# A change to a kernel

A Trainium2 kernel in raw Bass. Each change is traced through the code before it is run; then its result is given, and at the end why.

## The inputs

From the reference program:

~~~python
D_MODEL = 1024
BATCH = 1
SEQ = 1024
DEPTH = 2
DEC_BATCH = 8
DEC_SEQ = 4
PAST_LEN = 256
PAGE_SIZE = 128
N_A_LAYERS = DEPTH // 2
N_B_LAYERS = DEPTH - N_A_LAYERS
D_RNN = D_MODEL
N_LRU_BLOCKS = 8
LRU_BLOCK = D_RNN // N_LRU_BLOCKS
LRU_C = 8.0
CONV_A_WIDTH = 4
N_HEADS = 16
HEAD_DIM = D_MODEL // N_HEADS
D_FF = 3 * D_MODEL
CONV_F_WIDTH = 3
Q_BLOCK = 128
FORGET_BIAS_OFFSET = 3.0
RMS_EPS = 1e-6
kernel_name = "yoco_hawk_fox_convffn_step"
~~~

The reference program's inputs, by name, type and shape:

~~~text
x_prompt: float32 [1, 1024, 1024]
x_sample: float32 [8, 4, 1024]
cache_k: float32 [20, 128, 16, 64]
cache_v: float32 [20, 128, 16, 64]
cache_logf: float32 [20, 128, 16]
state_lru_h: float32 [1, 8, 1024]
state_lru_conv: float32 [1, 8, 3, 1024]
state_ffn_conv: float32 [2, 8, 2, 3072]
page_table: int32 [8, 2]
norm_a_g: float32 [1, 1024]
w_a_in: float32 [1, 1024, 2048]
conv_a_w: float32 [1, 4, 1024]
conv_a_b: float32 [1, 1024]
w_a_gate: float32 [1, 8, 128, 256]
b_a_gate: float32 [1, 8, 256]
lru_lambda: float32 [1, 1024]
w_a_out: float32 [1, 1024, 1024]
norm_f_g: float32 [2, 1024]
w_f_in: float32 [2, 1024, 6144]
conv_f_w: float32 [2, 3, 3072]
conv_f_b: float32 [2, 3072]
w_f_out: float32 [2, 3072, 1024]
norm_kv_g: float32 [1024]
w_kv: float32 [1024, 2064]
b_forget: float32 [16]
norm_b_g: float32 [1, 1024]
w_q: float32 [1, 1024, 1024]
w_o: float32 [1, 1024, 1024]
norm_out_g: float32 [1024]
~~~

## The kernel

This version passes the check below. Parts that the changes do not touch are left out, as marked.

~~~python
from contextlib import ExitStack
import numpy as np
import concourse.bass as bass
from concourse import mybir
F32 = mybir.dt.float32
F32R = mybir.dt.float32r
BF16 = mybir.dt.bfloat16
I32 = mybir.dt.int32
ALU = mybir.AluOpType
ACT = mybir.ActivationFunctionType
P = 128
D = 1024
KT = D // P
SEQ = 1024
DB, DS = 8, 4
NS = DB * DS
T = SEQ + NS
CH = T // 3
TAIL = SEQ - 2 * CH
NH, HD = 16, 64
NHP = NH // 2
# ... lines 22 to 25 left out
FSTEPS = DF // P // FT
FJ = 2 * FT + KT
NQB = SEQ // P
WA, WF = 4, 3
EPS = 1e-6
NEG = -3.0e38
SCALE = HD ** -0.5
DK = PAST + NS
# ... lines 34 to 40 stand in the diff
J_F1 = J_O + KT
J_END = J_F1 + FSTEPS * FJ
# ... lines 43 to 46 left out
def hybrid_step_kernel(nc, ins, outs):
    ctx = ExitStack()
    with ctx:
        base = (nc.sbuf_base + 31) // 32 * 32
        end = [base]
        def at(name, shape, dt, offset):
            return nc.alloc_sbuf_tensor_at(name, shape, dt, offset=offset)
        def region(floats):
            o = end[0]
            end[0] = o + (floats * 4 + 31) // 32 * 32
            assert end[0] <= nc.sbuf_usable_end, (end[0], nc.sbuf_usable_end)
            return o
# ... lines 59 to 66 stand in the diff
        YL = at("YL", [P, KT, T], F32R, o_y + 4 * KT * T)
        WR = at("WR", [P, 2, KT * P], F32, region(2 * KT * P))
        WH = at("WH", [P, 2, KT * P], F32R, region(2 * KT * P))
        WL = at("WL", [P, 2, KT * P], F32R, region(2 * KT * P))
        RS = at("RS", [P, T], F32, region(T))
        o_u = region(2 * T)
        U = at("U", [P, 2, T], F32, o_u)
        gains = at("gains", [P, 6, KT], F32, region(6 * KT))
        ones = at("ones", [P, P], F32, region(P))
# ... lines 76 to 81 stand in the diff
            words = int(np.prod(shape[1:]))
# ... lines 83 to 89 stand in the diff
        GI = at("GI", [P, 2, T], F32, o); o += 8 * T
        TM = at("TM", [P, 2, T], F32, o); o += 8 * T
        XCH = at("XCH", [P, T], F32R, o); o += 4 * T
# ... lines 93 to 101 stand in the diff
        clam = at("clam", [P, KT, 2], F32, o_s + 4 * 64)
# ... lines 103 to 109 stand in the diff
        FW = GW - (WF - 1)
        o = o_y + 8 * FT * T
# ... lines 112 to 121 left out
        VS = at("VS", [P, T], F32, o); o += 4 * T
# ... lines 123 to 157 left out
        psum = ctx.enter_context(nc.psum_tensor("psum", [P, 8, 512], F32))
        def acc(slot):
            return psum[:, 3 * slot:3 * slot + 3, 0:CH]
# ... lines 161 to 163 left out
        gain_ld, ones_ld, const_ld, gw_ld = sem("gain_ld"), sem("ones_ld"), sem("const_ld"), sem("gw_ld")
        x_ld = [sem(f"x_ld{n}") for n in range(KT)]
        raw_ld = [sem("raw_ld0"), sem("raw_ld1")]
        w_gained, w_hi, w_ready = sem("w_gained"), sem("w_hi"), sem("w_ready")
        job_done, acc_read = sem("job_done"), sem("acc_read")
        x_hi, x_lo, sq_done, sq_sum = sem("x_hi"), sem("x_lo"), sem("sq_done"), sem("sq_sum")
        ms_done, sqrt_done, rstd_ready = sem("ms_done"), sem("sqrt_done"), sem("rstd_ready")
        gw_hi, gw_lo, lam_step = sem("gw_hi"), sem("gw_lo"), sem("lam_step")
        a_pad, a_win, a_rows, a_conv = sem("a_pad"), sem("a_win"), sem("a_rows"), sem("a_conv")
        xc_done, xc_hi, xc_lo = sem("xc_done"), sem("xc_hi"), sem("xc_lo")
        gate_mm, gate_rd = sem("gate_mm"), sem("gate_rd")
# ... lines 175 to 180 stand in the diff
        f_c1, f_c2, f_c3, f_gelu = sem("f_c1"), sem("f_c2"), sem("f_c3"), sem("f_gelu")
        h_done, h_hi, h_lo, f_out = sem("h_done"), sem("h_hi"), sem("h_lo"), sem("f_out")
        b_const, fg_one, fg_step, fg_act = sem("b_const"), sem("fg_one"), sem("fg_step"), sem("fg_act")
        lf_ready, lf_out, nf_out = sem("lf_ready"), sem("lf_out"), sem("nf_out")
        lnt, lnx, df_mm, df_rd, qx_zero = sem("lnt"), sem("lnx"), sem("df_mm"), sem("df_rd"), sem("qx_zero")
        nf_ld, sel_ld, mask_ready = sem("nf_ld"), sem("sel_ld"), sem("mask_ready")
# ... lines 187 to 196 left out
        def wait(eng, s, v):
            if not isinstance(v, int) or v > 0:
                eng.wait_ge(s, v)
# ... lines 200 to 212 left out
        def load_weights(sp, src, first, per=0, step=0):
            first, per, step = fixed(first, per, step)
            J, par, (n, _) = first + per * step, first % 2, shape_of(first)
            wait(sp, w_ready, J - 1)
            sp.dma_start(WR[:, par, 0:n], src).then_inc(raw_ld[par], 16)
        def hi_weights(act, first, per=0, step=0):
            first, per, step = fixed(first, per, step)
            if first >= J_END:
                return
            J, par, (n, gained) = first + per * step, first % 2, shape_of(first)
            if gained:
                act.wait_ge(w_gained, J - J_FG + 1)
            else:
                act.wait_ge(raw_ld[par], 16 * (first // 2 + 1 + per // 2 * step))
            wait(act, job_done, J - 1)
            nc.scalar.activation(WH[:, par, 0:n], WR[:, par, 0:n], ACT.Copy).then_inc(w_hi, 1)
        def lo_weights(dve, first, per=0, step=0):
            first, per, step = fixed(first, per, step)
            if first >= J_END:
                return
            J, par, (n, _) = first + per * step, first % 2, shape_of(first)
            dve.wait_ge(w_hi, J + 1)
            nc.vector.tensor_tensor(WL[:, par, 0:n], WR[:, par, 0:n], WH[:, par, 0:n].bitcast(F32),
                                    ALU.subtract).then_inc(w_ready, 1)
        def k_step(k, slot, wslot, xh, xl, nk, m=P):
            wh = WH[:, wslot, k * m:(k + 1) * m]
            wl = WL[:, wslot, k * m:(k + 1) * m]
            for w, x, part in ((wh, xh, 0), (wh, xl, 1), (wl, xh, 2)):
                for c in range(3):
                    mm = nc.tensor.matmul(psum[0:m, 3 * slot + c, 0:CH], w, x[:, k, c * CH:(c + 1) * CH],
# ... lines 243 to 249 stand in the diff
            for k in range(nk):
                if before_k:
                    before_k(k)
# ... lines 253 to 258 stand in the diff
            return RS[:, :] if d == 0 else U[:, d % 2, :]
        def split_hi(act, p, d, ready, value, gain=None, split=True):
            act.wait_ge(ready, value)
            if split and gain is None:
                nc.scalar.activation(XH[:, d, :], X[:, d, :], ACT.Copy).then_inc(x_hi, 1)
            elif split:
# ... lines 265 to 271 stand in the diff
            if gain is None:
                ins_ = nc.vector.tensor_tensor(XL[:, d, :], X[:, d, :], XH[:, d, :].bitcast(F32), ALU.subtract)
            else:
                ins_ = nc.vector.scalar_tensor_tensor(XL[:, d, :], X[:, d, :], gains[:, gain, d:d + 1],
                                                      XH[:, d, :].bitcast(F32), ALU.mult, ALU.subtract)
            ins_.then_inc(x_lo, 1)
# ... lines 278 to 306 stand in the diff
            return x[:, start:start + DB * rows].rearrange("p (b r) -> p b r", r=rows)
        def scaled_in(dve, slot, buf, pad, rows):
# ... lines 309 to 313 left out
            return nc.vector.tensor_tensor(
                windows(buf, pad + SEQ, rows)[:, :, pad:rows],
                psum[:, 3 * slot + 2, TAIL:CH].rearrange("p (b r) -> p b r", r=DS),
# ... lines 317 to 340 stand in the diff
            for n in range(KT):
# ... lines 342 to 366 stand in the diff
            sp.wait_ge(a_out, 48)
            def ffn(L, step):
                first, fs = (J_F0, J_F1)[L], L * FSTEPS + step
                wait(sp, f_c3, 2 * FT * fs)
# ... lines 371 to 387 left out
            sp.wait_ge(job_done, J_FG)
            sp.wait_ge(f_out, 32 * FSTEPS)
            for dst, name in ((C0, "c0"), (C1, "c1"), (CN, "cn"), (DM, "dm"), (bfg, "bfg"),
# ... lines 391 to 403 stand in the diff
                        sp.dma_start(CC[:, b, g * PAGE:(g + 1) * PAGE],
# ... lines 405 to 447 left out
            for d in [3, 4, 0, 5, 6, 1, 7, 2]:
# ... lines 449 to 452 left out
                sp.dma_start(outs["y"][d], X[:, d, :]).then_inc(y_out, 16)
# ... lines 454 to 456 left out
            sp.wait_ge(v_out, 16 * NHP)
# ... lines 458 to 467 stand in the diff
                                      cst[:, n, :, :]).then_inc(a_win, 1)
# ... lines 469 to 490 stand in the diff
            def gain(first, per=0, t=0):
# ... lines 492 to 494 left out
                pool.wait_ge(raw_ld[par], 16 * (first // 2 + 1 + per // 2 * t))
                nc.gpsimd.tensor_tensor(w, w, g.unsqueeze(2).to_broadcast([P, KT, n // KT]),
                                        ALU.mult).then_inc(w_gained, 1)
# ... lines 498 to 500 left out
                add_square(pool, 2, d)
# ... lines 502 to 508 stand in the diff
            gain(J_QKV + 3)
# ... lines 510 to 514 left out
            sum_squares(pool, 3)
# ... lines 516 to 541 stand in the diff
                for c in range(3):
                    act.wait_ge(gate_mm, 3 * n + c + 1)
# ... lines 544 to 550 stand in the diff
                                     scale=clam[:, n, 1:2]).then_inc(tanh_done, 1)
                nc.scalar.activation(GR[:, n % 2, :], GR[:, n % 2, :], ACT.Exp,
                                     scale=clam[:, n, 0:1]).then_inc(a0_done, 1)
            def coefficients(n):
# ... lines 555 to 587 stand in the diff
                                     fst[:, f, :, :], ACT.Copy).then_inc(f_win, 1)
            def ffn(L, step, last):
                first = (J_F0, J_F1)[L]
# ... lines 591 to 695 left out
        def _(pe):
            def stream_ready(p):
                return lambda k: pe.wait_ge(x_lo, KT * p + k + 1)
            def gate_chunk(n, c):
                if c == 0:
# ... lines 701 to 707 stand in the diff
                    wh, wl = GWH[:, n, g * P:(g + 1) * P], GWL[:, n, g * P:(g + 1) * P]
                    nc.tensor.matmul(psum[:, 6 + g, 0:CH], wh, XCH[:, cols], start=True, stop=False)
# ... lines 710 to 726 stand in the diff
                    job(pe, first + j, FJ, step, XH, XL,
                        before_k=stream_ready(1 + 2 * L) if head and j == 0 else None)
# ... lines 729 to 740 left out
            mean_square(pe, 2)
# ... lines 742 to 748 stand in the diff
            pe.wait_ge(b_const, 16 * B_CONSTS)
# ... lines 750 to 870 left out
            for d in range(KT):
                job(pe, J_O + d, 0, 0, YH, YL, before_k=(lambda k: pe.wait_ge(o_lo, k + 1)) if d == 0 else None)
            ffn_layer(1)
            mean_square(pe, 4)
# ... lines 875 to 986 stand in the diff
                def hidden_lo(f):
                    dve.wait_ge(h_hi, L * FSTEPS * FT + f + 1 + FT * step)
                    nc.vector.tensor_tensor(FYL[:, f, :], U[:, f % 2, :], FYH[:, f, :].bitcast(F32),
                                            ALU.subtract).then_inc(h_lo, 1)
# ... lines 991 to 1166 left out
    first = np.where(t[:, None] <= keys[None, :], -1.0 / SCALE, 0.0)
# ... lines 1168 to 1170 left out
    own = (b[:, None] == b[None, :]) & (j[:, None] <= j[None, :])
# ... lines 1172 to 1183 left out
        "cvec": np.tile(np.array([[EPS, 1.0]], f), (P, 1)),
# ... lines 1185 to 1188 left out
def _tiles(w):
    k, m = w.shape
    return np.ascontiguousarray(w.reshape(k // P, P, m // P, P).transpose(2, 1, 0, 3)).reshape(m // P, P, -1)
# ... lines 1192 to 1194 left out
def kernel(x_prompt, x_sample, cache_k, cache_v, cache_logf, state_lru_h, state_lru_conv, state_ffn_conv,
# ... lines 1196 to 1203 left out
    w_in = a["w_a_in"][0]
# ... lines 1205 to 1208 left out
    order = [g * nft + FT * s + f for s in range(FSTEPS) for f in range(FT) for g in range(2)]
    arrays = {
# ... lines 1211 to 1217 stand in the diff
                                  _vec(a["lru_lambda"][0])[:, :, None]], axis=2)),
        "conv_state": c(_vec(a["state_lru_conv"][0]).transpose(0, 3, 1, 2)),
# ... lines 1220 to 1242 left out
    ins = {n: nc.dram_tensor(f"in_{n}", v.shape, mybir.dt.from_np(v.dtype), kind="ExternalInput").ap()
           for n, v in arrays.items()}
# ... lines 1245 to 1264 left out
~~~

## The check

Each version is built for the chip and then run in the instruction-level simulator with its race detector on. The run must end, and the outputs must be finite and agree with the reference within bounds. A version can fail by a data race, a semaphore race, a deadlock, NaN or inf, wrong values, a read of memory that it has not written, or a refusal by the build. The simulator fills memory that was never written with NaN and refuses most reads of bytes that still belong to an earlier tile.

## Change 1, to the kernel above

~~~diff
--- before.py
+++ after.py
@@ -34,7 +34,11 @@
 POOL_TILES = 3
 B_CONSTS = 6 + DB * NPG
 UNITS = 1 + 2 * NQB
-J_REC, J_BR, J_AOUT, J_F0 = 0, KT, 2 * KT, 3 * KT
+J_AOUT, J_F0 = 2 * KT, 3 * KT
+def rec_job(n):
+    return max(2 * n - 1, 0)
+def branch_job(n):
+    return min(2 * n + 2, J_AOUT - 1)
 J_FG = J_F0 + FSTEPS * FJ
 J_QKV = J_FG + 1
 J_O = J_QKV + 3 * NHP
@@ -59,8 +63,10 @@
         def sem(name):
             return ctx.enter_context(nc.semaphore(name))
         X = at("X", [P, KT, T], F32, region(KT * T))
-        XH = at("XH", [P, KT, T], F32R, region(KT * T))
-        XL = at("XL", [P, KT, T], F32R, region(KT * T))
+        o_x = region(2 * KT * T)
+        end_x = o_x + 8 * KT * T
+        XH = at("XH", [P, KT, T], F32R, o_x)
+        XL = at("XL", [P, KT, T], F32R, o_x + 4 * KT * T)
         o_y = region(2 * KT * T)
         end_y = o_y + 8 * KT * T
         YH = at("YH", [P, KT, T], F32R, o_y)
@@ -76,6 +82,7 @@
         ident = at("ident", [P, P], F32, region(P))
         cvec = at("cvec", [P, 2], F32, region(8))
         ptab = at("ptab", [1, DB * NPG], I32, region(16))
+        rcol = at("rcol", [P, 16], F32, region(16))
         o_c = region(800)
         o_s = region(488)
         def lay(o, name, shape, dt):
@@ -83,7 +90,7 @@
             return at(name, shape, dt, o), o + (4 * words + 31) // 32 * 32
         RW = SEQ + WA - 1 + DB * (DS + WA - 1)
         CW = RW - (WA - 1)
-        o = o_y
+        o = o_x
         RB, o_xc = lay(o, "RB", [P, 2, RW], F32)
         XC, o = lay(o_xc, "XC", [P, 2, RW], F32)
         GR = at("GR", [P, 2, T], F32, o); o += 8 * T
@@ -93,9 +100,9 @@
         XCL = at("XCL", [P, T], F32R, o); o += 4 * T
         GWH = at("GWH", [P, KT, 2 * P], F32R, o); o += 8 * KT * P
         GWL = at("GWL", [P, KT, 2 * P], F32R, o); o += 8 * KT * P
-        assert o <= end_y
-        GWR = at("GWR", [P, KT, 2 * P], F32, o_u)
-        hS = at("hS", [P, KT, DB, DS + 1], F32, o_xc)
+        assert o <= end_x
+        GWR = at("GWR", [P, KT, 2 * P], F32, o_xc)
+        SQ = [GR[:, 0, :], GR[:, 1, :], GI[:, 0, :], GI[:, 1, :], TM[:, 0, :], TM[:, 1, :], U[:, 0, :], U[:, 1, :]]
         aS = at("aS", [P, KT, DB, DS + 1], F32, o_c)
         bS = at("bS", [P, KT, DB, DS + 1], F32, o_c + 4 * 320)
         apar = at("apar", [P, KT, 8], F32, o_s)
@@ -103,7 +110,7 @@
         cst = at("cst", [P, KT, DB, WA - 1], F32, o_s + 4 * 80)
         cop = at("cop", [P, KT, WA - 1], F32, o_s + 4 * 272)
         cos = at("cos", [P, KT, DB, WA - 1], F32, o_s + 4 * 296)
-        hl = at("hl", [P, KT, 1 + DB], F32, o_s + 4 * 80)
+        hl = at("hl", [P, KT, 1 + DB], F32, o_c + 4 * 640)
         FYH = at("FYH", [P, FT, T], F32R, o_y)
         FYL = at("FYL", [P, FT, T], F32R, o_y + 4 * FT * T)
         GW = SEQ + WF - 1 + DB * (DS + WF - 1)
@@ -175,6 +182,8 @@
         tanh_done, a0_done, m_done, mm2_done = sem("tanh_done"), sem("a0_done"), sem("m_done"), sem("mm2_done")
         a_done, root_done, ix_done, b_done = sem("a_done"), sem("root_done"), sem("ix_done"), sem("b_done")
         scan_done, hs_done, h_dec = sem("scan_done"), sem("hs_done"), sem("h_dec")
+        sq_acc, root_ready, rc_ready, rs_t = sem("sq_acc"), sem("root_ready"), sem("rc_ready"), sem("rs_t")
+        rs_act, rs_dve, x_free = sem("rs_act"), sem("rs_dve"), sem("x_free")
         br_gelu, y_done, y_hi, y_lo = sem("br_gelu"), sem("y_done"), sem("y_hi"), sem("y_lo")
         a_out = sem("a_out")
         f_pad, f_par, f_win, f_rows = sem("f_pad"), sem("f_par"), sem("f_win"), sem("f_rows")
@@ -243,7 +252,7 @@
                                           start=(k == 0 and part == 0), stop=(k == nk - 1 and part == 2),
                                           skip_group_check=True)
             return mm
-        def job(pe, first, per, step, xh, xl, nk=KT, before_k=None, after_k=None, m=P):
+        def job(pe, first, per, step, xh, xl, nk=KT, before_k=None, after_k=None, m=P, freed=None):
             J, par = first + per * step, first % 2
             pe.wait_ge(w_ready, J + 1)
             wait(pe, acc_read, J - 1)
@@ -253,6 +262,8 @@
                 mm = k_step(k, par, par, xh, xl, nk, m)
                 if k == nk - 1:
                     mm.then_inc(job_done, 1)
+                elif freed is not None:
+                    mm.then_inc(freed, 1)
                 if after_k:
                     after_k(k)
         def square_to(d):
@@ -265,7 +276,7 @@
                 nc.scalar.activation(XH[:, d, :], X[:, d, :], ACT.Identity,
                                      scale=gains[:, gain, d:d + 1]).then_inc(x_hi, 1)
             if d >= 3:
-                act.wait_ge(sq_sum, 7 * p + d - 2)
+                act.wait_ge(sq_sum, 7 * (p - 1) + d - 2)
             nc.scalar.activation(square_to(d), X[:, d, :], ACT.Square).then_inc(sq_done, 1)
         def split_lo(dve, p, d, gain=None):
             dve.wait_ge(x_hi, KT * p + d + 1)
@@ -278,29 +289,29 @@
         def add_square(pool, p, d):
             pool.wait_ge(sq_done, KT * p + d + 1)
             if d >= 2:
-                pool.wait_ge(sq_sum, 7 * p + d - 1)
+                pool.wait_ge(sq_sum, 7 * (p - 1) + d - 1)
             nc.gpsimd.tensor_tensor(RS[:, :], RS[:, :], square_to(d), ALU.add).then_inc(sq_sum, 1)
         def sum_squares(pool, p):
             for d in range(1, KT):
                 add_square(pool, p, d)
         PIECES = [(6, 0, 512), (7, 512, SEQ), (6, SEQ, T)]
         def mean_square(pe, p):
-            pe.wait_ge(sq_sum, 7 * (p + 1))
+            pe.wait_ge(sq_sum, 7 * p)
             for c, (bank, a, b) in enumerate(PIECES):
                 if c == 2:
-                    pe.wait_ge(sqrt_done, 3 * p + 1)
+                    pe.wait_ge(sqrt_done, 3 * (p - 1) + 1)
                 nc.tensor.matmul(psum[:, bank, 0:b - a], ones[:, :], RS[:, a:b],
                                  start=True, stop=True).then_inc(ms_done, 1)
         def root(act, p):
             for c, (bank, a, b) in enumerate(PIECES):
-                act.wait_ge(ms_done, 3 * p + c + 1)
+                act.wait_ge(ms_done, 3 * (p - 1) + c + 1)
                 nc.scalar.activation(RS[:, a:b], psum[:, bank, 0:b - a], ACT.Sqrt,
                                      bias=cvec[:, 0:1]).then_inc(sqrt_done, 1)
         def inverse(dve, p):
             for c, (_, a, b) in enumerate(PIECES):
-                dve.wait_ge(sqrt_done, 3 * p + c + 1)
+                dve.wait_ge(sqrt_done, 3 * (p - 1) + c + 1)
                 nc.vector.reciprocal(RS[:, a:b], RS[:, a:b]).then_inc(rstd_ready, 1)
-            dve.wait_ge(rstd_ready, 3 * (p + 1))
+            dve.wait_ge(rstd_ready, 3 * p)
         def thirds(x):
             return x.rearrange("p (a b) -> p a b", a=3)
         def windows(x, start, rows):
@@ -317,24 +328,6 @@
                 RS[:, SEQ:T].rearrange("p (b r) -> p b r", r=DS), ALU.mult)
         def scaled(dve, slot, out):
             return nc.vector.tensor_tensor(thirds(out), acc(slot), thirds(RS[:, :]), ALU.mult)
-        def i_times_xc(pool, n):
-            pool.wait_ge(gate_rd, 6 * (n + 1))
-            nc.gpsimd.tensor_tensor(GI[:, n % 2, :], GI[:, n % 2, :], XC[:, n % 2, 0:T],
-                                    ALU.mult).then_inc(ix_done, 1)
-        def decay_of_state(pool, n):
-            pool.wait_ge(mm2_done, n + 1)
-            nc.gpsimd.tensor_scalar(aS[:, n, :, 1:], TM[:, n % 2, SEQ:T].rearrange("p (b r) -> p b r", r=DS),
-                                    -1.0, 1.0, ALU.mult, ALU.add).then_inc(a_done, 1)
-            nc.gpsimd.tensor_scalar(TM[:, n % 2, 0:SEQ], TM[:, n % 2, 0:SEQ], -1.0, 1.0,
-                                    ALU.mult, ALU.add).then_inc(a_done, 1)
-        def input_of_state(pool, n):
-            pool.wait_ge(root_done, n + 1)
-            pool.wait_ge(ix_done, n + 1)
-            nc.gpsimd.tensor_tensor(bS[:, n, :, 1:], GI[:, n % 2, SEQ:T].rearrange("p (b r) -> p b r", r=DS),
-                                    GR[:, n % 2, SEQ:T].rearrange("p (b r) -> p b r", r=DS),
-                                    ALU.mult).then_inc(b_done, 1)
-            nc.gpsimd.tensor_tensor(GI[:, n % 2, 0:SEQ], GI[:, n % 2, 0:SEQ], GR[:, n % 2, 0:SEQ],
-                                    ALU.mult).then_inc(b_done, 1)
         block = ctx.enter_context(nc.Block())
         @block.sync
         def _(sp):
@@ -342,25 +335,25 @@
                 sp.dma_start(X[:, n, :], ins["xT"][n]).then_inc(x_ld[n], 16)
                 if n == 0:
                     sp.dma_start(gains[:, :, :], ins["gains"]).then_inc(gain_ld, 16)
-                    sp.dma_start(ones[:, :], ins["ones"]).then_inc(ones_ld, 16)
-                    sp.dma_start(cvec[:, :], ins["cvec"]).then_inc(ones_ld, 16)
-                    load_weights(sp, ins["wa"][0], 0)
-            load_weights(sp, ins["wa"][1], 1)
+                if n < 2:
+                    load_weights(sp, ins["wa"][n], n)
+            sp.dma_start(ones[:, :], ins["ones"]).then_inc(ones_ld, 16)
+            sp.dma_start(ident[:, :], ins["ident"]).then_inc(ones_ld, 16)
+            sp.dma_start(cvec[:, :], ins["cvec"]).then_inc(ones_ld, 16)
             sp.dma_start(apar[:, :, :], ins["apar"]).then_inc(const_ld, 16)
             sp.dma_start(cst[:, :, :, :], ins["conv_state"]).then_inc(const_ld, 16)
             sp.dma_start(bS[:, :, :, :], ins["h0"]).then_inc(const_ld, 16)
-            sp.dma_start(ident[:, :], ins["ident"]).then_inc(const_ld, 16)
             sp.dma_start(ptab[:, :], ins["pages"]).then_inc(const_ld, 16)
-            sp.wait_ge(sq_sum, 7)
             sp.dma_start(GWR[:, :, :], ins["wg"]).then_inc(gw_ld, 16)
-            for J in range(2, J_F0):
+            for J in range(2, J_AOUT + 3):
                 load_weights(sp, ins["wa"][J], J)
-                n = J - 12
-                if 0 <= n < KT:
-                    sp.wait_ge(y_done, n + 1)
-                    sp.dma_start(X[:, n, :], ins["xT"][n]).then_inc(x_ld[n], 16)
+            for n in range(KT):
+                sp.wait_ge(y_lo, n + 1)
+                sp.dma_start(X[:, n, :], ins["xT"][n]).then_inc(x_ld[n], 16)
+                if n >= 3:
+                    load_weights(sp, ins["wa"][J_AOUT + n], J_AOUT + n)
             sp.wait_ge(a_rows, 2 * KT)
-            sp.wait_ge(h_dec, 3)
+            sp.wait_ge(h_dec, 2 * KT)
             sp.dma_start(outs["conv_p"], cop[:, :, :]).then_inc(a_out, 16)
             sp.dma_start(outs["conv_s"], cos[:, :, :, :]).then_inc(a_out, 16)
             sp.dma_start(outs["hlast"], hl[:, :, :]).then_inc(a_out, 16)
@@ -391,13 +384,13 @@
                               (maskF, "mask")):
                 sp.dma_start(dst[:, :], ins[name]).then_inc(b_const, 16)
             load_weights(sp, ins["wqkv"][0, 2], J_QKV + 2)
-            sp.wait_ge(const_ld, 80)
+            sp.wait_ge(const_ld, 64)
             page = [sp.value_load(ptab[0:1, j:j + 1], min_val=0, max_val=ins["clf"].shape[0] - 1)
                     for j in range(DB * NPG)]
             for b in range(DB):
                 for g in range(NPG):
                     sp.dma_start(LP[:, g, b, :], ins["clf"][page[NPG * b + g]]).then_inc(b_const, 16)
-            sp.wait_ge(sq_sum, 7 * 3)
+            sp.wait_ge(sq_sum, 7 * 2)
             def load_cache(name, hp):
                 for b in range(DB):
                     for g in range(NPG):
@@ -458,10 +451,10 @@
             sp.wait_ge(lf_out, 16)
         @block.gpsimd
         def _(pool):
+            nc.gpsimd.memset(rcol[:, :], 1.0).then_inc(a_pad, 1)
             nc.gpsimd.memset(RB[:, :, 0:WA - 1], 0.0).then_inc(a_pad, 1)
             nc.gpsimd.memset(aS[:, :, :, 0:1], 0.0).then_inc(a_pad, 1)
-            sum_squares(pool, 0)
-            pool.wait_ge(const_ld, 80)
+            pool.wait_ge(const_ld, 64)
             def conv_rows(n):
                 wait(pool, xc_done, 2 * (n - 1))
                 nc.gpsimd.tensor_copy(windows(RB[:, n % 2, :], WA - 1 + SEQ, DS + WA - 1)[:, :, 0:WA - 1],
@@ -469,22 +462,13 @@
             conv_rows(0)
             conv_rows(1)
             for n in range(KT):
-                pool.wait_ge(acc_read, J_REC + n + 1)
+                pool.wait_ge(acc_read, rec_job(n) + 1)
                 nc.gpsimd.tensor_copy(cop[:, n, :], RB[:, n % 2, SEQ:SEQ + WA - 1]).then_inc(a_rows, 1)
                 nc.gpsimd.tensor_copy(cos[:, n, :, :],
                                       windows(RB[:, n % 2, :], WA - 1 + SEQ, DS + WA - 1)[:, :, DS:]
                                       ).then_inc(a_rows, 1)
-                if n >= 2:
-                    i_times_xc(pool, n - 2)
                 if n + 2 < KT:
                     conv_rows(n + 2)
-                if n >= 2:
-                    decay_of_state(pool, n - 2)
-                    input_of_state(pool, n - 2)
-            for n in (KT - 2, KT - 1):
-                i_times_xc(pool, n)
-                decay_of_state(pool, n)
-                input_of_state(pool, n)
             sum_squares(pool, 1)
             pool.wait_ge(job_done, J_F0)
             nc.gpsimd.memset(GB[:, 0:WF - 1], 0.0).then_inc(f_pad, 1)
@@ -502,7 +486,7 @@
             gain(J_QKV + 1)
             nc.gpsimd.memset(ON16[:, :], 1.0).then_inc(fg_one, 1)
             pool.wait_ge(b_const, 16 * B_CONSTS)
-            pool.wait_ge(const_ld, 80)
+            pool.wait_ge(ones_ld, 48)
             nc.gpsimd.tensor_copy(identB[:, :], ident[:, :]).then_inc(mask_ready, 1)
             nc.gpsimd.tensor_copy(maskB[:, :], maskF[:, :]).then_inc(mask_ready, 1)
             gain(J_QKV + 2)
@@ -516,26 +500,39 @@
             pool.wait_ge(job_done, J_F1)
             nc.gpsimd.memset(GB[:, 0:WF - 1], 0.0).then_inc(f_pad, 1)
             sum_squares(pool, 4)
-            pool.wait_ge(rstd_ready, 15)
+            pool.wait_ge(rstd_ready, 12)
             for d in range(POOL_TILES):
                 pool.wait_ge(y_gained, d + 1)
                 nc.gpsimd.tensor_tensor(X[:, d, :], X[:, d, :], RS[:, :], ALU.mult).then_inc(yp_done, 1)
         @block.scalar
         def _(act):
+            act.wait_ge(a_pad, 1)
+            nc.scalar.activation(rcol[:, 9:10], rcol[:, 10:11], ACT.Sqrt).then_inc(root_ready, 1)
             act.wait_ge(gain_ld, 16)
             for d in range(KT):
-                split_hi(act, 0, d, x_ld[d], 16, gain=0)
-                if d == 0:
-                    hi_weights(act, 0)
-            hi_weights(act, 1)
-            act.wait_ge(ones_ld, 32)
-            root(act, 0)
+                act.wait_ge(x_ld[d], 16)
+                nc.scalar.activation(YH[:, d, :], X[:, d, :], ACT.Identity,
+                                     scale=gains[:, 0, d:d + 1]).then_inc(x_hi, 1)
+                nc.scalar.activation(SQ[d], X[:, d, :], ACT.Square).then_inc(sq_done, 1)
+                if d < 2:
+                    hi_weights(act, d)
+            act.wait_ge(ones_ld, 48)
+            act.wait_ge(ms_done, 1)
+            nc.scalar.activation(rcol[:, 0:8], psum[:, 6, 0:8], ACT.Sqrt, bias=cvec[:, 0:1]).then_inc(root_ready, 1)
+            nc.scalar.activation(rcol[0:NS, 8:9], psum[0:NS, 6, 8:9], ACT.Sqrt,
+                                 bias=cvec[0:NS, 0:1]).then_inc(root_ready, 1)
+            act.wait_ge(rs_t, 2)
+            nc.scalar.activation(RS[:, 512:SEQ], psum[:, 6, :], ACT.Copy).then_inc(rs_act, 1)
+            act.wait_ge(gw_ld, 16)
+            nc.scalar.activation(GWH[:, :, :], GWR[:, :, :], ACT.Copy).then_inc(gw_hi, 1)
             for func, n in ((ACT.Exp, 1), (ACT.Ln, 2)):
                 act.wait_ge(lam_step, n)
                 nc.scalar.activation(clam[:, :, 0], clam[:, :, 0], func,
                                      bias=(0.0 if func == ACT.Exp else cvec[:, 1:2])).then_inc(lam_step, 1)
-            act.wait_ge(gw_ld, 16)
-            nc.scalar.activation(GWH[:, :, :], GWR[:, :, :], ACT.Copy).then_inc(gw_hi, 1)
+            def conv_hi(n):
+                act.wait_ge(xc_done, 2 * (n + 1))
+                wait(act, gate_mm, 3 * n)
+                nc.scalar.activation(XCH[:, :], XC[:, n % 2, 0:T], ACT.Copy).then_inc(xc_hi, 1)
             def gates(n):
                 if n >= 2:
                     act.wait_ge(scan_done, n - 1)
@@ -544,7 +541,6 @@
                     for bank, out, bias in ((6, GR, 5), (7, GI, 6)):
                         nc.scalar.activation(out[:, n % 2, c * CH:(c + 1) * CH], psum[:, bank, 0:CH],
                                              ACT.Sigmoid, bias=apar[:, n, bias:bias + 1]).then_inc(gate_rd, 1)
-            def decay(n):
                 act.wait_ge(gate_rd, 6 * (n + 1))
                 act.wait_ge(lam_step, 5)
                 nc.scalar.activation(TM[:, n % 2, :], GR[:, n % 2, :], ACT.Tanh,
@@ -555,33 +551,47 @@
                 act.wait_ge(mm2_done, n + 1)
                 nc.scalar.activation(GR[:, n % 2, :], GR[:, n % 2, :], ACT.Sqrt,
                                      scale=-1.0).then_inc(root_done, 1)
+                nc.scalar.activation(TM[:, n % 2, 0:SEQ], TM[:, n % 2, 0:SEQ], ACT.Identity,
+                                     bias=cvec[:, 1:2], scale=-1.0).then_inc(a_done, 1)
+                nc.scalar.activation(aS[:, n, :, 1:], TM[:, n % 2, SEQ:T].rearrange("p (b r) -> p b r", r=DS),
+                                     ACT.Identity, bias=cvec[:, 1:2], scale=-1.0).then_inc(a_done, 1)
+            def branch(n):
+                act.wait_ge(acc_read, branch_job(n) + 1)
+                nc.scalar.activation(U[:, n % 2, :], U[:, n % 2, :], ACT.Gelu_apprx_tanh).then_inc(br_gelu, 1)
             def y_split_hi(n):
-                act.wait_ge(y_done, n + 1)
-                nc.scalar.activation(YH[:, n, :], U[:, n % 2, :], ACT.Copy).then_inc(y_hi, 1)
-            for w in range(1, J_F0 + 1):
-                hi_weights(act, w + 1)
-                if 0 <= w - 9 < KT:
-                    act.wait_ge(acc_read, w)
-                    nc.scalar.activation(U[:, (w - 9) % 2, :], U[:, (w - 9) % 2, :],
-                                         ACT.Gelu_apprx_tanh).then_inc(br_gelu, 1)
-                if 0 <= w - 2 < KT:
-                    gates(w - 2)
-                if w - 1 < KT:
-                    n = w - 1
-                    act.wait_ge(xc_done, 2 * (n + 1))
-                    wait(act, gate_mm, 3 * n)
-                    nc.scalar.activation(XCH[:, :], XC[:, n % 2, 0:T], ACT.Copy).then_inc(xc_hi, 1)
-                if 0 <= w - 3 < KT:
-                    coefficients(w - 3)
-                if 0 <= w - 2 < KT:
-                    decay(w - 2)
-                if 0 <= w - 10 < KT - 1:
-                    y_split_hi(w - 10)
-                if w == 16:
-                    y_split_hi(KT - 1)
-                if w > J_AOUT:
-                    d = w - 1 - J_AOUT
-                    split_hi(act, 1, d, acc_read, J_AOUT + d + 1, gain=1)
+                if n < KT - 1:
+                    act.wait_ge(x_free, n + 1)
+                else:
+                    act.wait_ge(job_done, J_AOUT)
+                act.wait_ge(y_done, 2 * (n + 1))
+                nc.scalar.activation(YH[:, n, :], X[:, n, :], ACT.Copy).then_inc(y_hi, 1)
+            hi_weights(act, 2)
+            hi_weights(act, 3)
+            conv_hi(0)
+            for n in range(KT - 1):
+                gates(n)
+                if n == 0:
+                    conv_hi(1)
+                else:
+                    hi_weights(act, rec_job(n + 1) + 2)
+                    conv_hi(n + 1)
+                hi_weights(act, branch_job(n) + 2)
+                coefficients(n)
+                branch(n)
+            for n in range(4):
+                y_split_hi(n)
+            gates(KT - 1)
+            for n in range(4, 6):
+                y_split_hi(n)
+            coefficients(KT - 1)
+            y_split_hi(6)
+            hi_weights(act, J_AOUT + 1)
+            branch(KT - 1)
+            y_split_hi(KT - 1)
+            act.wait_ge(a_rows, 2 * KT)
+            for d in range(KT):
+                hi_weights(act, J_AOUT + d + 2)
+                split_hi(act, 1, d, acc_read, J_AOUT + d + 1, gain=1)
             root(act, 1)
             def conv_rows(f):
                 nc.scalar.activation(windows(GB[:, :], WF - 1 + SEQ, DS + WF - 1)[:, :, 0:WF - 1],
@@ -701,7 +711,8 @@
                     pe.wait_ge(xc_lo, n + 1)
                     if n == 0:
                         pe.wait_ge(gw_lo, 1)
-                        pe.wait_ge(sqrt_done, 3)
+                        pe.wait_ge(rs_act, 1)
+                        pe.wait_ge(rs_dve, 2)
                 wait(pe, gate_rd, 2 * (3 * n + c))
                 cols = slice(c * CH, (c + 1) * CH)
                 for g in range(2):
@@ -710,17 +721,49 @@
                     nc.tensor.matmul(psum[:, 6 + g, 0:CH], wh, XCL[:, cols], start=False, stop=False)
                     mm = nc.tensor.matmul(psum[:, 6 + g, 0:CH], wl, XCH[:, cols], start=False, stop=True)
                 mm.then_inc(gate_mm, 1)
-            for J in range(J_F0):
-                if J < J_AOUT:
-                    n = J - 2
-                    job(pe, J, 0, 0, XH, XL, before_k=stream_ready(0) if J == 0 else None,
-                        after_k=(lambda k: gate_chunk(n, k - 2) if k in (2, 3, 4) else None) if 0 <= n < KT else None)
-                    if J == 0:
-                        pe.wait_ge(ones_ld, 32)
-                        mean_square(pe, 0)
-                else:
-                    job(pe, J, 0, 0, YH, YL,
-                        before_k=(lambda k: pe.wait_ge(y_lo, k + 1)) if J == J_AOUT else None)
+            for k in range(KT):
+                pe.wait_ge(x_lo, k + 1)
+                for J in range(2):
+                    if k == 0:
+                        pe.wait_ge(w_ready, J + 1)
+                    mm = k_step(k, J, J, YH, YL, KT)
+                    if k == KT - 1:
+                        mm.then_inc(job_done, 1)
+            pe.wait_ge(ones_ld, 48)
+            pe.wait_ge(sq_acc, KT - 1)
+            for i in range(9):
+                m = min(P, T - P * i)
+                mm = nc.tensor.matmul(psum[0:m, 6, i:i + 1], SQ[0][:, P * i:P * i + m], ones[:, 0:1],
+                                      start=(i == 0), stop=(i == 8), skip_group_check=True)
+            mm.then_inc(ms_done, 1)
+            pe.wait_ge(rc_ready, 1)
+            for i in range(8):
+                mm = nc.tensor.transpose(psum[:, 7 - i // 4, P * (i % 4):P * (i % 4 + 1)],
+                                         rcol[:, i:i + 1].to_broadcast([P, P]), ident[:, :])
+                if i % 4 == 3:
+                    mm.then_inc(rs_t, 1)
+            pe.wait_ge(rs_dve, 1)
+            nc.tensor.transpose(psum[:, 7, 0:NS], rcol[0:NS, 8:9].to_broadcast([NS, P]),
+                                ident[0:NS, 0:NS]).then_inc(rs_t, 1)
+            for J in range(2, J_AOUT):
+                n = J // 2 - 1 if J == 2 else (J - 1) // 2
+                last = J == J_AOUT - 1
+                def between(k):
+                    if (J == 2 or J % 2) and k in (2, 3, 4):
+                        gate_chunk(n, k - 2)
+                job(pe, J, 0, 0, YH, YL, after_k=between, freed=x_free if last else None)
+            for J in (J_AOUT, J_AOUT + 1):
+                pe.wait_ge(w_ready, J + 1)
+                pe.wait_ge(acc_read, J - 1)
+                for k in range(KT - 1):
+                    if J == J_AOUT:
+                        pe.wait_ge(y_lo, k + 1)
+                    k_step(k, J % 2, J % 2, YH, YL, KT)
+            pe.wait_ge(y_lo, KT)
+            for J in (J_AOUT, J_AOUT + 1):
+                k_step(KT - 1, J % 2, J % 2, YH, YL, KT).then_inc(job_done, 1)
+            for J in range(J_AOUT + 2, J_F0):
+                job(pe, J, 0, 0, YH, YL)
             def ffn(L, step, head=False):
                 first = (J_F0, J_F1)[L]
                 for j in range(2 * FT):
@@ -742,7 +785,7 @@
             job(pe, J_QKV, 0, 0, XH, XL)
             job(pe, J_QKV + 1, 0, 0, XH, XL)
             pe.wait_ge(lf_ready, 1)
-            pe.wait_ge(sqrt_done, 9)
+            pe.wait_ge(sqrt_done, 6)
             nc.tensor.transpose(O_ps[0:NS, 0:NH], VS[0:NH, SEQ:T], ident[0:NH, 0:NH]).then_inc(lnt, 1)
             job(pe, J_QKV + 2, 0, 0, XH, XL)
             pe.wait_ge(acc_read, J_QKV + 3)
@@ -875,112 +918,150 @@
         @block.vector
         def _(dve):
             for d in range(KT):
-                split_lo(dve, 0, d, gain=0)
-                if d == 0:
-                    lo_weights(dve, 0)
-            lo_weights(dve, 1)
-            dve.wait_ge(const_ld, 80)
+                dve.wait_ge(x_hi, d + 1)
+                nc.vector.scalar_tensor_tensor(YL[:, d, :], X[:, d, :], gains[:, 0, d:d + 1],
+                                               YH[:, d, :].bitcast(F32), ALU.mult, ALU.subtract).then_inc(x_lo, 1)
+                if d < 2:
+                    lo_weights(dve, d)
+                if d > 0:
+                    dve.wait_ge(sq_done, d + 1)
+                    wait(dve, sq_acc, d - 1)
+                    nc.vector.tensor_tensor(SQ[0], SQ[0], SQ[d], ALU.add).then_inc(sq_acc, 1)
+            dve.wait_ge(root_ready, 3)
+            nc.vector.reciprocal(rcol[:, 0:9], rcol[:, 0:9]).then_inc(rc_ready, 1)
+            dve.wait_ge(rs_t, 1)
+            nc.vector.tensor_copy(RS[:, 0:512], psum[:, 7, :]).then_inc(rs_dve, 1)
+            dve.wait_ge(rs_t, 3)
+            nc.vector.tensor_copy(RS[:, SEQ:T], psum[:, 7, 0:NS]).then_inc(rs_dve, 1)
+            dve.wait_ge(const_ld, 64)
             nc.vector.scalar_tensor_tensor(clam[:, :, 0], apar[:, :, 7], -1.0, apar[:, :, 7],
                                            ALU.mult, ALU.min).then_inc(lam_step, 1)
-            inverse(dve, 0)
-            dve.wait_ge(lam_step, 3)
-            nc.vector.scalar_tensor_tensor(clam[:, :, 1], apar[:, :, 7], 0.0, clam[:, :, 0],
-                                           ALU.min, ALU.subtract).then_inc(lam_step, 1)
-            dve.wait_ge(lam_step, 4)
-            nc.vector.tensor_scalar(clam[:, :, 0], clam[:, :, 1], 8.0, None, ALU.mult)
-            nc.vector.tensor_scalar(clam[:, :, 1], clam[:, :, 1], -4.0, None, ALU.mult).then_inc(lam_step, 1)
             dve.wait_ge(gw_hi, 1)
             nc.vector.tensor_tensor(GWL[:, :, :], GWR[:, :, :], GWH[:, :, :].bitcast(F32),
                                     ALU.subtract).then_inc(gw_lo, 1)
-            def tail_b(n):
+            dve.wait_ge(rs_act, 1)
+            dve.wait_ge(rs_dve, 2)
+            def rec_in(n):
+                J, b = rec_job(n), n % 2
+                dve.wait_ge(job_done, J + 1)
+                if n >= 2:
+                    dve.wait_ge(a_rows, 2 * (n - 1))
+                scaled_in(dve, J % 2, RB[:, b, :], WA - 1, DS + WA - 1).then_inc(acc_read, 1)
+                lo_weights(dve, J + 2)
+            def conv(n):
+                b = n % 2
+                if n == 0:
+                    dve.wait_ge(a_pad, 3)
+                    dve.wait_ge(gw_lo, 1)
+                if n >= 2:
+                    dve.wait_ge(ix_done, n - 1)
+                dve.wait_ge(a_win, n + 1)
+                dve.wait_ge(acc_read, rec_job(n) + 1)
+                nc.vector.tensor_scalar(XC[:, b, 0:CW], RB[:, b, 3:RW], apar[:, n, 3:4], apar[:, n, 4:5],
+                                        ALU.mult, ALU.add).then_inc(a_conv, 1)
+                for s in (2, 1):
+                    dve.wait_ge(a_conv, 3 * n + 3 - s)
+                    nc.vector.scalar_tensor_tensor(XC[:, b, 0:CW], RB[:, b, s:s + CW], apar[:, n, s:s + 1],
+                                                   XC[:, b, 0:CW], ALU.mult, ALU.add).then_inc(a_conv, 1)
+                dve.wait_ge(a_conv, 3 * n + 3)
+                nc.vector.scalar_tensor_tensor(XC[:, b, 0:SEQ], RB[:, b, 0:SEQ], apar[:, n, 0:1],
+                                               XC[:, b, 0:SEQ], ALU.mult, ALU.add).then_inc(xc_done, 1)
+                nc.vector.scalar_tensor_tensor(
+                    XC[:, b, SEQ:T].rearrange("p (b r) -> p b r", r=DS),
+                    windows(RB[:, b, :], SEQ + 3, DS + 3)[:, :, 0:DS], apar[:, n, 0:1],
+                    windows(XC[:, b, :], SEQ + 3, DS + 3)[:, :, 0:DS],
+                    ALU.mult, ALU.add).then_inc(xc_done, 1)
+            def conv_lo(n):
+                dve.wait_ge(xc_hi, n + 1)
+                nc.vector.tensor_tensor(XCL[:, :], XC[:, n % 2, 0:T], XCH[:, :].bitcast(F32),
+                                        ALU.subtract).then_inc(xc_lo, 1)
+            def complement(n):
+                dve.wait_ge(tanh_done, n + 1)
+                dve.wait_ge(a0_done, n + 1)
+                nc.vector.scalar_tensor_tensor(TM[:, n % 2, :], GR[:, n % 2, :], 1.0, TM[:, n % 2, :],
+                                               ALU.add, ALU.mult).then_inc(m_done, 1)
+            def minus_square(n):
+                dve.wait_ge(m_done, n + 1)
+                nc.vector.scalar_tensor_tensor(GR[:, n % 2, :], TM[:, n % 2, :], 2.0, TM[:, n % 2, :],
+                                               ALU.subtract, ALU.mult).then_inc(mm2_done, 1)
+            def i_times_xc(n):
+                dve.wait_ge(gate_rd, 6 * (n + 1))
+                nc.vector.tensor_tensor(GI[:, n % 2, :], GI[:, n % 2, :], XC[:, n % 2, 0:T],
+                                        ALU.mult).then_inc(ix_done, 1)
+            def branch_in(n):
+                J = branch_job(n)
+                dve.wait_ge(job_done, J + 1)
+                scaled(dve, J % 2, U[:, n % 2, :]).then_inc(acc_read, 1)
+                lo_weights(dve, J + 2)
+            def state(n):
+                b = n % 2
+                dve.wait_ge(root_done, n + 1)
+                dve.wait_ge(ix_done, n + 1)
+                nc.vector.tensor_tensor(GI[:, b, 0:SEQ], GI[:, b, 0:SEQ], GR[:, b, 0:SEQ], ALU.mult).then_inc(b_done, 1)
+                nc.vector.tensor_tensor(bS[:, n, :, 1:], GI[:, b, SEQ:T].rearrange("p (b r) -> p b r", r=DS),
+                                        GR[:, b, SEQ:T].rearrange("p (b r) -> p b r", r=DS), ALU.mult).then_inc(b_done, 1)
+                dve.wait_ge(a_done, 2 * (n + 1))
                 dve.wait_ge(b_done, 2 * (n + 1))
-                dve.wait_ge(a_done, 2 * (n + 1))
-                nc.vector.tensor_tensor_scan(X[:, n, 0:SEQ], TM[:, n % 2, 0:SEQ], GI[:, n % 2, 0:SEQ], 0.0,
+                nc.vector.tensor_tensor_scan(X[:, n, 0:SEQ], TM[:, b, 0:SEQ], GI[:, b, 0:SEQ], 0.0,
                                              ALU.mult, ALU.add).then_inc(scan_done, 1)
+                own = [t[:, n, :, :].rearrange("p b r -> p (b r)") for t in (bS, aS)]
+                nc.vector.tensor_tensor_scan(own[0], own[1], own[0], 0.0, ALU.mult, ALU.add).then_inc(hs_done, 1)
+                dve.wait_ge(scan_done, n + 1)
+                nc.vector.tensor_copy(hl[:, n, 0:1], X[:, n, SEQ - 1:SEQ]).then_inc(h_dec, 1)
+                dve.wait_ge(hs_done, n + 1)
+                nc.vector.tensor_copy(hl[:, n, 1:], bS[:, n, :, DS]).then_inc(h_dec, 1)
             def branch_y(n):
+                b = n % 2
                 dve.wait_ge(br_gelu, n + 1)
-                nc.vector.tensor_tensor(U[:, n % 2, :], U[:, n % 2, :], X[:, n, :], ALU.mult).then_inc(y_done, 1)
-            def branch_lo(n):
+                dve.wait_ge(h_dec, 2 * (n + 1))
+                nc.vector.tensor_tensor(X[:, n, 0:SEQ], U[:, b, 0:SEQ], X[:, n, 0:SEQ], ALU.mult).then_inc(y_done, 1)
+                nc.vector.tensor_tensor(X[:, n, SEQ:T].rearrange("p (b r) -> p b r", r=DS),
+                                        U[:, b, SEQ:T].rearrange("p (b r) -> p b r", r=DS),
+                                        bS[:, n, :, 1:], ALU.mult).then_inc(y_done, 1)
+            def y_split_lo(n):
                 dve.wait_ge(y_hi, n + 1)
-                nc.vector.tensor_tensor(YL[:, n, :], U[:, n % 2, :], YH[:, n, :].bitcast(F32),
+                nc.vector.tensor_tensor(YL[:, n, :], X[:, n, :], YH[:, n, :].bitcast(F32),
                                         ALU.subtract).then_inc(y_lo, 1)
-            for w in range(1, J_F0 + 1):
-                J, n3 = w - 1, w - 3
-                if 0 <= n3 < KT:
-                    dve.wait_ge(tanh_done, n3 + 1)
-                    dve.wait_ge(a0_done, n3 + 1)
-                    nc.vector.scalar_tensor_tensor(TM[:, n3 % 2, :], GR[:, n3 % 2, :], 1.0, TM[:, n3 % 2, :],
-                                                   ALU.add, ALU.mult).then_inc(m_done, 1)
+            rec_in(0)
+            conv(0)
+            rec_in(1)
+            conv_lo(0)
+            conv(1)
+            for n in range(KT - 1):
+                if n == 0:
+                    conv_lo(1)
+                    complement(0)
+                    minus_square(0)
+                else:
+                    rec_in(n + 1)
+                    complement(n)
+                    conv(n + 1)
+                    minus_square(n)
+                    conv_lo(n + 1)
+                i_times_xc(n)
+                branch_in(n)
+                state(n)
+                branch_y(n)
+            for n in range(4):
+                y_split_lo(n)
+            complement(KT - 1)
+            minus_square(KT - 1)
+            y_split_lo(4)
+            y_split_lo(5)
+            i_times_xc(KT - 1)
+            y_split_lo(6)
+            branch_in(KT - 1)
+            state(KT - 1)
+            branch_y(KT - 1)
+            y_split_lo(KT - 1)
+            for d in range(KT):
+                J = J_AOUT + d
                 dve.wait_ge(job_done, J + 1)
-                if J < J_BR:
-                    if J >= 2:
-                        dve.wait_ge(a_rows, 2 * (J - 1))
-                    scaled_in(dve, J % 2, RB[:, J % 2, :], WA - 1, DS + WA - 1).then_inc(acc_read, 1)
-                elif J < J_AOUT:
-                    n = J - J_BR
-                    wait(dve, y_lo, n - 1)
-                    scaled(dve, J % 2, U[:, n % 2, :]).then_inc(acc_read, 1)
-                else:
-                    d = J - J_AOUT
-                    dve.wait_ge(x_ld[d], 32)
-                    nc.vector.tensor_tensor(thirds(X[:, d, :]), acc(J % 2), thirds(X[:, d, :]),
-                                            ALU.add).then_inc(acc_read, 1)
+                dve.wait_ge(x_ld[d], 32)
+                nc.vector.tensor_tensor(thirds(X[:, d, :]), acc(J % 2), thirds(X[:, d, :]),
+                                        ALU.add).then_inc(acc_read, 1)
                 lo_weights(dve, J + 2)
-                if 0 <= n3 < KT:
-                    dve.wait_ge(m_done, n3 + 1)
-                    nc.vector.scalar_tensor_tensor(GR[:, n3 % 2, :], TM[:, n3 % 2, :], 2.0, TM[:, n3 % 2, :],
-                                                   ALU.subtract, ALU.mult).then_inc(mm2_done, 1)
-                if J < J_BR:
-                    b = J % 2
-                    if J == 0:
-                        dve.wait_ge(a_pad, 2)
-                    if J >= 2:
-                        dve.wait_ge(ix_done, J - 1)
-                    dve.wait_ge(a_win, J + 1)
-                    dve.wait_ge(acc_read, J + 1)
-                    nc.vector.tensor_scalar(XC[:, b, 0:CW], RB[:, b, 3:RW], apar[:, J, 3:4], apar[:, J, 4:5],
-                                            ALU.mult, ALU.add).then_inc(a_conv, 1)
-                    for s in (2, 1):
-                        dve.wait_ge(a_conv, 3 * J + 3 - s)
-                        nc.vector.scalar_tensor_tensor(XC[:, b, 0:CW], RB[:, b, s:s + CW], apar[:, J, s:s + 1],
-                                                       XC[:, b, 0:CW], ALU.mult, ALU.add).then_inc(a_conv, 1)
-                    dve.wait_ge(a_conv, 3 * J + 3)
-                    nc.vector.scalar_tensor_tensor(XC[:, b, 0:SEQ], RB[:, b, 0:SEQ], apar[:, J, 0:1],
-                                                   XC[:, b, 0:SEQ], ALU.mult, ALU.add).then_inc(xc_done, 1)
-                    nc.vector.scalar_tensor_tensor(
-                        XC[:, b, SEQ:T].rearrange("p (b r) -> p b r", r=DS),
-                        windows(RB[:, b, :], SEQ + 3, DS + 3)[:, :, 0:DS], apar[:, J, 0:1],
-                        windows(XC[:, b, :], SEQ + 3, DS + 3)[:, :, 0:DS],
-                        ALU.mult, ALU.add).then_inc(xc_done, 1)
-                if J < J_BR:
-                    dve.wait_ge(xc_hi, J + 1)
-                    nc.vector.tensor_tensor(XCL[:, :], XC[:, J % 2, 0:T], XCH[:, :].bitcast(F32),
-                                            ALU.subtract).then_inc(xc_lo, 1)
-                if 0 <= n3 < KT:
-                    tail_b(n3)
-                if w == 10:
-                    dve.wait_ge(b_done, 2 * KT)
-                    dve.wait_ge(a_done, 2 * KT)
-                    nc.vector.tensor_tensor_scan(hS[:, :, :, :].rearrange("p n b r -> p (n b r)"),
-                                                 aS[:, :, :, :].rearrange("p n b r -> p (n b r)"),
-                                                 bS[:, :, :, :].rearrange("p n b r -> p (n b r)"), 0.0,
-                                                 ALU.mult, ALU.add).then_inc(hs_done, 1)
-                    dve.wait_ge(hs_done, 1)
-                    dve.wait_ge(scan_done, KT)
-                    nc.vector.tensor_copy(X[:, :, SEQ:T].rearrange("p n (b r) -> p n b r", r=DS),
-                                          hS[:, :, :, 1:]).then_inc(h_dec, 1)
-                    nc.vector.tensor_copy(hl[:, :, 0], X[:, :, SEQ - 1]).then_inc(h_dec, 1)
-                    nc.vector.tensor_copy(hl[:, :, 1:], hS[:, :, :, DS]).then_inc(h_dec, 1)
-                    dve.wait_ge(h_dec, 3)
-                if 0 <= w - 10 < KT - 1:
-                    branch_y(w - 10)
-                    if w == 16:
-                        branch_y(KT - 1)
-                    branch_lo(w - 10)
-                    if w == 16:
-                        branch_lo(KT - 1)
-                if w > J_AOUT:
-                    split_lo(dve, 1, J - J_AOUT, gain=1)
+                split_lo(dve, 1, d, gain=1)
             inverse(dve, 1)
             def ffn(L, step, last):
                 first = (J_F0, J_F1)[L]
@@ -1211,7 +1292,8 @@
         "xT": c(x.T).reshape(KT, P, T),
         "gains": c(np.stack([_vec(g) for g in (a["norm_a_g"][0], a["norm_f_g"][0], a["norm_kv_g"],
                                               a["norm_b_g"][0], a["norm_f_g"][1], a["norm_out_g"])], axis=1)),
-        "wa": np.concatenate([_tiles(w_in[:, D:]), _tiles(w_in[:, :D]), _tiles(a["w_a_out"][0])]),
+        "wa": np.concatenate([np.concatenate([_tiles(w_in[:, D:]), _tiles(w_in[:, :D])])[np.argsort(
+            [rec_job(n) for n in range(KT)] + [branch_job(n) for n in range(KT)])], _tiles(a["w_a_out"][0])]),
         "wg": c(a["w_a_gate"][0].transpose(1, 0, 2)),
         "apar": c(np.concatenate([_vec(a["conv_a_w"][0]).transpose(0, 2, 1), _vec(a["conv_a_b"][0])[:, :, None],
                                   a["b_a_gate"][0].reshape(KT, 2, P).transpose(2, 0, 1),
~~~

### Trace

1. Hunks in order.
- Constants: `rec_job`, `branch_job` replace J_REC/J_BR.
- Layout: XH/XL named inside `o_x`; `rcol` added; RB, XC, GR, GI, TM, XCH, XCL, GWH, GWL move from `o_y` to `o_x`; GWR goes to `o_xc`; `SQ` aliases GR, GI, TM, U; hS is removed; hl moves to `o_c`.
- Semaphores: sq_acc, root_ready, rc_ready, rs_t, rs_act, rs_dve, x_free.
- `job` gains `freed`.
- Norm helpers: sq_sum, sqrt_done, ms_done and rstd_ready are rebased from p to p-1.
- Pool gate helpers are removed.
- SP loads are reordered; const_ld becomes 64, ones_ld 48.
- Pool: rcol memset, no pass-0 sum.
- Act: pass 0 writes YH and SQ[d], makes root columns, then interleaves gates and branches.
- PE: jobs 0 and 1 interleaved, column norm in bank 6, transposes in banks 6 and 7, new job order.
- DVE: matching schedule with a per-block state scan.
- Host: `wa` permuted.

2. Job numbers. rec_job gives 0, 1, 3, 5, 7, 9, 11, 13. branch_job gives 2, 4, ..., 14, then min(16, 15) = 15. All of 0..15 appear once, and the `argsort` over the concatenated list puts the tiles in that order.

3. Layout. RW = 1024+3+56 = 1083, so RB and XC take 8672 bytes each. GR, GI, TM take 25344; XCH and XCL 8448; GWH and GWL 16384. The sum is 67520 against 8·8·1056 = 67584, so `assert o <= end_x` holds. GWR needs 8192 of XC's 8672. hl needs 72 words from word 640 of 800. SBUF grows by 64 bytes plus rounding.

4. GWR under XC: could `conv(0)` overwrite it early? `dve.wait_ge(gw_lo, 1)` precedes the first XC write, and gw_lo follows gw_hi. Both readers are done.

5. Pass-0 norm. Act writes SQ[0..7]; DVE adds d = 1..7 into SQ[0], each after `sq_done, d + 1` and `sq_acc, d - 1`. PE waits `sq_acc, KT - 1` = 7. Nine matmuls write bank 6, columns 0..8, the last on 32 partitions. Only i = 0 has start. By the Trainium skill's PSUM page it clears the bank's written bits on its quadrants, and the others overwrite disjoint columns. Then `mm.then_inc(ms_done, 1)` raises ms_done from 0 to 1. Act waits `ms_done, 1` and reads into rcol. Partitions 32..127 of rcol column 8 hold the memset's 1.0, so the reciprocal reads written bytes.

6. Broadcast of the root. Transposes 0..3 go to bank 7, 4..7 to bank 6, with rs_t 1 and 2. DVE copies bank 7 after 1, Act copies bank 6 after 2, and the tail transpose into bank 7 waits `rs_dve, 1`. The first gate waits `rs_act, 1` and `rs_dve, 2` before reusing banks 6 and 7. No collision here.

7. Do the weights go round? Act rounds jobs 2, 3, then 4 at n=0, 5 and 6 at n=1, 15 and 16 at n=6, then 17. DVE's lo order is the same: rec_in(0) gives 2, rec_in(1) gives 3, branch_in(0) gives 4, rec_in(2) gives 5, branch_in(7) gives 17. SP's last load before the X reload, J = 18, waits w_ready 17, which branch_in(6) supplies with job 16. J = 19 waits w_ready 18, from branch_in(7), which does not depend on the reload.

8. Can the last block deadlock? In job 15 PE frees k = 0..3 and stops in `gate_chunk(7, 1)` for gate_rd 44. Act's `y_split_hi(3)` needs x_free 4, given by the k=3 step before that gate. Act then enters gates(7) and PE continues. y_split_hi(6) needs x_free 7 (k=6), also given before job 15 ends. hi(17) needs job_done 16, which job 15 supplies. No cycle.

9. First trips: J = 2 carries gates of n=0, J = 3 those of n=1, J = 5 n=2, J = 15 n=7. gate_chunk(1,0) waits xc_lo 2, from conv_lo(1) on DVE after conv(1). Act's conv_hi(1) waits gate_mm 3, from J = 2. This moves. A middle trip: DVE `rec_in(4)` waits job_done 8 and a_rows 6, both from earlier stages.

10. XH overwriting RB/GR in pass 1. `act.wait_ge(a_rows, 2 * KT)` covers Pool's RB reads; acc_read J_AOUT+1 comes from a DVE add behind state(7) and branch_y(7), whose a_done and root_done waits cover Act's work. The gate matmuls were waited for through gate_mm. Covered.

11. Now the rebased norm counts. sq_sum received nothing in pass 0, so `7 * (p - 1)` and `7 * p` fit. sqrt_done received nothing, because pass 0 uses root_ready; `3 * (p - 1) + 1` fits, as does the changed 9 → 6. rstd_ready received nothing either; 15 → 12 fits.
Does ms_done also stand at 0 when pass 1 begins? Step 5 says no: the column norm left it at 1.
`root` waits `act.wait_ge(ms_done, 3 * (p - 1) + c + 1)`. For p=1: c=0 waits 1, c=1 waits 2, c=2 waits 3. `mean_square(pe, 1)` raises it to 2, 3, 4. So each wait is one increment short.

12. Does something else order `root(act, 1)`? On Act it follows `split_hi(act, 1, 7, ...)` directly. That call's last wait inside is `sq_sum, 7*0 + 7 - 2` = 5, then Square(7) increments sq_done to 16. Pool's add of d=7 needs sq_done 16 and only then updates RS. PE's `mean_square(pe, 1)` needs sq_sum 7, so its matmul into bank 6 comes later still. Act's c=0 wait for 1 is already met, so Act reads `psum[:, 6, 0:512]` and writes `RS[:, 0:512]` with no edge after Pool's add or PE's matmul. Pool adds into RS meanwhile, and PE reads RS for the mean. Those accesses are unordered.

13. c=1 is also short: ms_done 2 comes from the c=0 matmul, so Act may read bank 7 while PE writes it. c=2 waits 3, while PE's third matmul itself waits `sqrt_done, 1` and raises 4; Act may read bank 6 columns 0..31 before that result. The same offset recurs at root p=2 with wait 4, already reached by pass 1. No loop forms, since the waits are too weak rather than too strong.

14. Weighing. The earlier phases (norm 0, gates, scans, job order) closed. The fault first met is root(1), on every schedule: its wait is met by the pass-0 increment, leaving RS and bank 6 unordered between Act, Pool and PE. Wrong values would follow too, but the race detector should object at the access first. The increments all come from PE in order, so a semaphore race is the less likely label. The forecast is a data race on RS or PSUM bank 6.

Verdict before the run: it fails with a data race (chance of passing: 4 in 100).

### Result

The version deadlocked.

~~~text
DeadlockException: Deadlock detected!
simulate(): machine quiescent with 21 timeline(s) still parked — deadlock:
  core 0 I-156: parked on SemWait { wait: SyncWait { sync_type: semaphore, id: 116, ant_name: Some("w_ready"), wait_mode: sem_ge_imm, wait_value: Some(5), wait_reg: None }, receive_overhead_ns: 0 }
  core 0 I-2017: parked on SemWait { wait: SyncWait { sync_type: semaphore, id: 118, ant_name: Some("acc_read"), wait_mode: sem_ge_imm, wait_value: Some(4), wait_reg: None }, receive_overhead_ns: 35 }
  core 0 I-20438: parked on SemWait { wait: SyncWait { sync_type: semaphore, id: 134, ant_name: Some("xc_hi"), wait_mode: sem_ge_imm, wait_value: Some(2), wait_reg: None }, receive_overhead_ns: 7 }
[cut]
~~~

## Trying a fix

In the printed part, DVE's `conv_lo(1)` is parked on `xc_hi` 2; acc_read 4 fits Pool's third trip, and `w_ready` 5 the load of job 6. The rest is cut. Act raises `xc_hi` to 2 in `conv_hi(1)`, behind `gates(0)`, which now contains `act.wait_ge(lam_step, 5)`. DVE's first operation, Exp and Ln give 3; the change deleted the DVE lines giving 4 and 5 along with `inverse(dve, 0)`, so Act stays there. A repair must restore them: they also write the scales in `clam`, which a lower wait would leave missing. They go before `rec_in`, ahead of any DVE wait on gates. Separately, steps 11 to 13 hold: column norm leaves ms_done at 1, so `root` needs one count more.

~~~diff
--- before.py
+++ after.py
@@ -305,5 +305,5 @@
         def root(act, p):
             for c, (bank, a, b) in enumerate(PIECES):
-                act.wait_ge(ms_done, 3 * (p - 1) + c + 1)
+                act.wait_ge(ms_done, 3 * (p - 1) + c + 2)
                 nc.scalar.activation(RS[:, a:b], psum[:, bank, 0:b - a], ACT.Sqrt,
                                      bias=cvec[:, 0:1]).then_inc(sqrt_done, 1)
@@ -942,4 +942,10 @@
             dve.wait_ge(rs_act, 1)
             dve.wait_ge(rs_dve, 2)
+            dve.wait_ge(lam_step, 3)
+            nc.vector.scalar_tensor_tensor(clam[:, :, 1], apar[:, :, 7], 0.0, clam[:, :, 0],
+                                           ALU.min, ALU.subtract).then_inc(lam_step, 1)
+            dve.wait_ge(lam_step, 4)
+            nc.vector.tensor_scalar(clam[:, :, 0], clam[:, :, 1], 8.0, None, ALU.mult)
+            nc.vector.tensor_scalar(clam[:, :, 1], clam[:, :, 1], -4.0, None, ALU.mult).then_inc(lam_step, 1)
             def rec_in(n):
                 J, b = rec_job(n), n % 2
~~~

Act issues Exp and Ln before `gates(0)`, so the restored wait for `lam_step` 3 is met, and 5 releases Act with both `clam` columns written. For p = 1 the root waits become 2, 3 and 4, matching the three matmuls after the column norm; p = 4 ends at 13, the total. No space is added. The risk is another fault hidden in the long reordered schedule or a left-out use of these counts; a recount of the printed stages found none. Chance of passing: 84 in 100.

The patched version passed the check.

The patched version passed, though it was not run on a chip. The run bears out both hunks together; none tested the `root` count alone. The patch cures the deadlock and the short `ms_done` waits, and keeps the whole change. The restored lines stand behind DVE's waits for `rs_act` and `rs_dve`, which they do not need; they could follow the `GWL` subtraction, since they need only `lam_step` 3 and `apar`.

## Why change 1 failed

A wait for at least a count ends only if that many increments can arrive, and the printed code supplies two too few for Act's. Before the change DVE issued the missing two after `inverse(dve, 0)`, before its job loop. A chip would hang too: the Trainium skill's page on debugging hangs names an unsatisfiable semaphore wait as a cause.

The trace in hindsight. Step 1 says only that DVE gets a "matching schedule" and never lists the deleted `dve.wait_ge(lam_step, 3)` block. No step counts `lam_step`. Step 9 follows `conv_hi(1)` to `gate_mm` 3 and says "This moves", but Act must first pass the wait inside `gates(0)`. Step 7, from job 4 on, and step 8 assume the same progress, so step 8's "No cycle" concerns a part never reached.

Steps 11 to 13 name a second fault that the code bears out, and the patched version mends it with the larger wait in `root`. Step 14 was wrong to call it the fault first met, as the run stops before `root(act, 1)`; no run showed its race. Step 14 was also wrong to say that the earlier phases, the gates among them, had "closed": `gates(0)` is where Act stops.

To carry over. When a reschedule rewrites an engine's block, recount every semaphore whose increments stood in deleted lines, here `lam_step`, against each surviving wait, and see that the increments it counts do not themselves stand behind it. Do it before ranking any fault that lies later in the program.
